# A change to a kernel

A Trainium2 kernel in raw Bass. Each change is traced through the code before it is run; then its result is given, and at the end why.

## The inputs

From the reference program:

~~~python
D_MODEL = 1024
BATCH = 1
SEQ = 256
DEPTH = 2
CHUNK = 64
HEAD_DIM = 128
MIX_WIDTH = D_MODEL
RET_WIDTH = MIX_WIDTH // 2
SB_WIDTH = MIX_WIDTH - RET_WIDTH
N_RET_HEADS = RET_WIDTH // HEAD_DIM
N_SB_HEADS = SB_WIDTH // HEAD_DIM
D_FF = ((8 * D_MODEL // 3 + 255) // 256) * 256
SB_BLOCK = 128
ROPE_BASE = 10000.0
EPS = 1e-6
IN_WIDTHS = (RET_WIDTH, RET_WIDTH, RET_WIDTH, RET_WIDTH, SB_WIDTH, SB_WIDTH, SB_WIDTH)
IN_WIDTH = sum(IN_WIDTHS)
IN_SPLITS = tuple(int(c) for c in np.cumsum(IN_WIDTHS)[:-1])
GRID_W = 64
CTX_LEN = 256
N_MOD = 9
D_FF_2 = int(math.ceil(8 * D_MODEL / 3 / 128)) * 128
FFN_RES = 0.5
NEG_INF = -1e30
A_WIDTH = D_MODEL // 4
A_HEADS = 4
A_HEAD_DIM = A_WIDTH // A_HEADS
CHUNK_2 = 128
B_WIDTH = D_MODEL // 2
B_HEADS = 4
B_V_DIM = B_WIDTH // B_HEADS
B_QK_DIM = B_V_DIM // 2
C_WIDTH = D_MODEL // 4
C_HEAD_DIM = 64
C_HEADS = C_WIDTH // C_HEAD_DIM
C_KV_HEADS = 2
C_GROUP = C_HEADS // C_KV_HEADS
WINDOW = 128
BLK = 128
W_UV_A = 2 * A_WIDTH
def setup_inputs(seed=0):
    out = dict(first_inputs(seed))
    for name, value in second_inputs(seed + 1).items():
        if name != "x":
            out[name + "_2"] = value
    return out
def setup_inputs(seed=0):
    import zlib
    import numpy as np
    out = dict(_drawn_inputs(seed))
    spreads = {}
    factors = {'ret_norm_g': 5.776,
     'sb_norm_g': 3.325,
     'norm2_g': 3.087,
     'final_g': 2.813,
     'norm_pre_2': 4.546,
     'norm_post_2': 5.186,
     'gmlp_v_gain_2': 25.357,
     'gmlp_b_s_2': 73.425,
     'diff_subln_2': 200.0,
     'swa_sink_2': 8.0}
    for name, (base, spread) in spreads.items():
        noise = np.random.default_rng([zlib.crc32(name.encode()), seed]).standard_normal(out[name].shape)
        drawn = base * np.exp(spread * noise) if base else spread * noise
        out[name] = __import__('jax').numpy.asarray(drawn.astype(out[name].dtype))
    for name, factor in factors.items():
        out[name] = (out[name] * factor).astype(out[name].dtype)
    return out
~~~

## The kernel

This version passes the check below. Parts that the changes do not touch are left out, as marked.

~~~python
from collections import Counter
from contextlib import ExitStack
import math
import concourse.bass as bass
from concourse import mybir
F32 = mybir.dt.float32
F32R = mybir.dt.float32r
ALU = mybir.AluOpType
ACT = mybir.ActivationFunctionType
AX_X = mybir.AxisListType.X
P = 128
D = 1024
# ... lines 13 to 15 left out
DEPTH = 2
# ... lines 17 to 26 left out
HEADS = 8
# ... lines 28 to 35 left out
LEAD, TRAIL = 0, 1
# ... lines 37 to 42 left out
def wide_tiles(s, c, st):
    if across(s, c):
        return []
    if s["kind"] == "mix" and s["tt"] == 2 and s["cols"][c] < 2:
        return s["tall"][0] + s["tall"][1] if st == TRAIL else []
    return s["wide"][st]
def plan():
# ... lines 50 to 54 left out
        last = l == DEPTH - 1
# ... lines 56 to 60 left out
    for i, s in enumerate(subs):
# ... lines 62 to 71 left out
        s["tall"] = [[0], [1]] if s["tt"] == 2 else [[2, 3], [0, 1]]
# ... lines 73 to 92 left out
SUBS, N_UNITS = plan()
def progress():
    done, taken, share = {}, {}, {}
    count = tiles = 0
    for s in SUBS:
# ... lines 98 to 118 left out
def mod_plan():
# ... lines 120 to 126 left out
    for i, g in ((1, 0), (3, 1)):
        s = SUBS[i]
        chunks = [s["u_wide"] + 4 * c + 3 for c in range(1, s["chunks"])]
        host(g, lead_passes(s, chunks, [2, 1] * 4 + [2, 2]), s["u_wide"] + 41)
    for i, g in ((4, 2), (6, 4), (7, 6)):
        first = SUBS[i]["u_wide"] + 4
# ... lines 133 to 144 left out
def weight_units():
    out = []
    for s in SUBS:
# ... lines 148 to 153 left out
def jobs_of(s):
    tiles = (2, 3, 0, 1) if s["tt"] == 4 else (0, 1)
    out = [("B", hg, t) for hg in range(4) for t in tiles]
    for there in ([(2, 3), (0, 1)] if s["tt"] == 4 else [(0, 1)]):
        out += [("C", hg, t) for hg in (4, 5) for t in there]
# ... lines 159 to 165 left out
TURNED = [{0: 0, 1: 1, 5: 2, 9: 3, 13: 4, 17: 5}, {0: 0, 1: 1, 3: 2, 5: 3, 8: 4, 9: 5}]
# ... lines 167 to 172 left out
def turned_before(l, j):
    return sum(step <= j for step in TURNED[l])
# ... lines 175 to 178 left out
def build(nc, a, out):
    ctx = ExitStack()
    with ctx:
        cursor = [max(nc.sbuf_base + 31, 16512) // 32 * 32]
        places = {}
        def at(name, shape, dt, offset):
            return nc.alloc_sbuf_tensor_at(name, shape, dt, offset=offset)
        def region(name, size):
            places[name] = cursor[0]
            cursor[0] += (size + 31) // 32 * 32
            assert cursor[0] <= nc.sbuf_usable_end, (name, cursor[0])
            return places[name]
        def sb(name, shape, dt=F32):
            return at(name, shape, dt, region(name, 4 * math.prod(shape[1:])))
        raw = sb("raw", [P, RING, UNIT])
        whi = sb("whi", [P, RING, UNIT], F32R)
        wlo = sb("wlo", [P, RING, UNIT], F32R)
        x = sb("x", [P, 4, D])
        ahi = sb("ahi", [P, 1024], F32R)
        alo = sb("alo", [P, 1024], F32R)
        rows = sb("rows", [P, 4, D])
        r_m = region("m", 16384)
        mraw = at("mraw", [P, 4, 2, CH], F32, r_m)
        macc = at("macc", [P, 2, 4, CH], F32, places["rows"])
        prob = at("prob", [P, 2, 2, 512], F32, r_m)
        vsq = at("vsq", [P, 4, 256], F32, r_m + 8192)
        ws = at("ws", [P, 4, P], F32, r_m + 12288)
        wmask = at("wmask", [P, 2, 256], F32, r_m + 14336)
        r_x = region("xs", 32768)
        xhi = at("xhi", [P, KD, 512], F32R, r_x)
        xlo = at("xlo", [P, KD, 512], F32R, r_x + 16384)
        xhi1 = at("xhi1", [P, KD, 256], F32R, r_x)
        xlo1 = at("xlo1", [P, KD, 256], F32R, r_x + 8192)
        es = at("es", [P, 4, 384], F32, r_x + 16384)
        wts = at("wts", [P, 4, 384], F32, r_x + 22528)
# ... lines 214 to 221 stand in the diff
        proj1 = at("proj1", [P, 2, 3584], F32, r_h)
        rope1 = at("rope1", [P, 2, D], F32, r_h + 28672)
        mixT1 = at("mixT1", [P, KD, 256], F32, r_h + 36864)
        proj2 = at("proj2", [P, 4, 2560], F32, r_h)
        rope2 = at("rope2", [P, 2, 512], F32, r_h + 40960)
        r_g = region("g", 8192)
        sgate = at("sgate", [P, 4, 256], F32, r_g)
        pgate = at("pgate", [P, 2, 512], F32, r_g)
        wT = at("wT", [P, 2, 2, 512], F32, r_g)
        hrow = at("hrow", [P, 4, 256], F32, r_g + 4096)
# ... lines 232 to 239 stand in the diff
        ones = sb("ones", [P, P])
        r_stick = region("stick", 2048)
        tri = at("tri", [P, P], F32, r_stick)
        future = at("future", [P, 384], F32, r_stick + 512)
        vgain = at("vgain", [P, DEPTH, 256], F32, r_stick)
        cs2 = sb("cs2", [P, 2, 2, 64])
        cols = sb("cols", [P, 15, KD])
        post = sb("post", [P, 6, KD])
        zero = sb("zero", [P, 1])
        bmod = sb("bmod", [P, DEPTH, N_MOD * KD])
        cT = sb("cT", [P, KD, 2])
        mrow = sb("mrow", [P, CH])
        unit_col = sb("unit_col", [P, 2, 32])
        modT = sb("modT", [P, DEPTH, N_MOD * KD, 2])
        bcol = sb("bcol", [P, DEPTH, 4])
        acol = sb("acol", [P, 2, KD])
        gcol = sb("gcol", [P, 2, KD])
        mixcol = sb("mixcol", [P, KD])
        lamw = at("lamw", [P, DEPTH, 4, 64], F32, places["rows"] + 12288)
        lprod = at("lprod", [P, DEPTH, 2, 64], F32, places["rows"] + 8192)
        lsum = sb("lsum", [P, DEPTH, 2])
        nlam = sb("nlam", [P, DEPTH])
        sink = sb("sink", [P, DEPTH, 4])
        nsink = sb("nsink", [P, DEPTH, 4])
        sq = sb("sq", [P, 4])
        sqy = sb("sqy", [P, 4, 2])
        ms = sb("ms", [P, 16])
# ... lines 267 to 278 left out
        ps = ctx.enter_context(nc.psum_tensor("ps", [P, 8 * BANK], F32))
        def bank(b, lo=0, hi=BANK):
            return ps[:, BANK * b + lo:BANK * b + hi]
        def sem(name):
            return ctx.enter_context(nc.semaphore(name))
# ... lines 284 to 306 left out
        chunk_taken = sem("chunk_taken")
# ... lines 308 to 311 left out
        gate_done = sem("gate_done")
        hT_done = sem("hT_done")
        c_silu = sem("c_silu")
        sq_done = sem("sq_done")
        sqy_halves = sem("sqy_halves")
        z_halves = sem("z_halves")
        ms_ready = sem("ms_ready")
        rstd_ready = sem("rstd_ready")
        rstd_first = sem("rstd_first")
        xn_ready = sem("xn_ready")
        tr_ready = sem("tr_ready")
        f_ready = sem("f_ready")
        f_act = sem("f_act")
        xhi_ready = sem("xhi_ready")
        xs_ready = sem("xs_ready")
        y_ready = sem("y_ready")
        x_ready = sem("x_ready")
        cols_ready = sem("cols_ready")
        gains_stored = sem("gains_stored")
        grow_ready = sem("grow_ready")
        dve_link = sem("dve_link")
        act_link = sem("act_link")
        pool_link = sem("pool_link")
        lam_ready = sem("lam_ready")
        lexp_ready = sem("lexp_ready")
        rope_done = sem("rope_done")
        rg_done = sem("rg_done")
# ... lines 339 to 345 stand in the diff
        s_ready = sem("s_ready")
        exponent_ready = sem("exponent_ready")
        w_ready = sem("w_ready")
        v_ready = sem("v_ready")
        o_copied = sem("o_copied")
        v_scaled = sem("v_scaled")
        mixed_ready = sem("mixed_ready")
        g_copied = sem("g_copied")
        gelu_done = sem("gelu_done")
        max_ready = sem("max_ready")
        exp_ready = sem("exp_ready")
        prob_ready = sem("prob_ready")
        wT_ready = sem("wT_ready")
        wT_copied = sem("wT_copied")
        mix_ready = sem("mix_ready")
        mixT_dve = sem("mixT_dve")
        mixT_act = sem("mixT_act")
        gains = nc.dram_tensor("gains", (2, D), F32).ap()
        n_small, n_late, n_block2 = 3, 4, 4
        LATE_AT = {6: ("cs1", cs1), 8: ("tri", tri), 9: ("future", future), 12: ("rmask", rmask)}
        BLOCK2_AT = {20: ("bmod", bmod), 22: ("cs2", cs2), 23: ("post", post), 24: ("bcol", bcol)}
        CTX_AT = SUBS[3]["u_wide"] + 16
        block = ctx.enter_context(nc.Block())
        def accumulator(q):
            return macc
        def c_n1(l):
            return l
# ... lines 373 to 403 left out
        PASS_OF = {number: DONE[key] for key, number in SHARE.items()}
        RSTD_AT, count = {(0, LEAD): 1, (0, TRAIL): 2}, 2
        for s in SUBS[:-1]:
            count += {"ffn": 0, "ret": 2, "mix": 2 + s["tt"] // 2}[s["kind"]]
            for st in (LEAD, TRAIL):
                count += len(s["tall"][st]) if s["blk"] == 2 else 2 * (s["i"] == 2 * DEPTH - 1 and st == TRAIL)
                count += len(SUBS[s["i"] + 1]["wide"][st])
# ... lines 411 to 417 left out
        X_AT, count = {}, 0
        for s in SUBS:
            for st in (LEAD, TRAIL):
                for t in s["tall"][st]:
                    count += 1
                    X_AT[s["i"], t] = count
                    if s["i"] == 2 * DEPTH - 1:
                        count += 1
                        X_AT["final", t] = count
        X_LAST = [X_AT[len(SUBS) - 1, t] for t in (0, 1)]
        @block.sync
        def _(sp):
# ... lines 430 to 441 left out
            def load_mods(u):
                if u == SUBS[6]["u_wide"] + 2:
                    sp.wait_ge(a_split, SUBS[6]["a0"])
# ... lines 445 to 452 left out
            def constant(name, dst, sem_, broadcast=False):
                src = a[name].partition_broadcast(P) if broadcast else a[name]
                sp.dma_start(dst[tuple([slice(None)] * len(dst.shape))], src).then_inc(sem_, 16)
# ... lines 456 to 467 left out
            for u in range(RING, N_UNITS):
# ... lines 469 to 480 left out
                if u == SUBS[2 * DEPTH]["u_wide"]:
                    sp.wait_ge(a_split, SUBS[2 * DEPTH - 2]["a0"] + 1)
                    constant("vgain", vgain, vgain_landed, True)
            for t in range(2):
                sp.wait_ge(x_ready, X_LAST[t])
# ... lines 486 to 488 left out
        def _(pe):
            n = Counter()
            pe.sem_inc(hT_done, LEAD4)
            def mm(o, lhsT, rhs, start, stop):
                return nc.tensor.matmul(o, lhsT, rhs, start=start, stop=stop, skip_group_check=True)
            def before_the_end(s):
                return 2 if s["blk"] == 1 else 3
            def transposes_in(s, st, which=(0, 1)):
# ... lines 497 to 500 left out
                for i, t in enumerate(tiles):
# ... lines 502 to 505 left out
                    elif s["i"]:
                        pe.wait_ge(x_ready, X_AT[s["i"] - 1, t])
# ... lines 508 to 516 left out
            def mod_sum(q):
# ... lines 518 to 521 left out
                for i in range(parts):
                    for j in range(4):
                        last = mm(ps[32 * j:32 * j + 32, 2 * BANK:3 * BANK], unit_col[:, i, :], accumulator(q)[:, i, j, :],
# ... lines 525 to 547 left out
            def wide_pass(s, c, st):
                tiles = wide_tiles(s, c, st)
                nt = len(s["wide"][st])
                for u in range(4 if tiles else 0):
                    unit = s["u_wide"] + 4 * c + u
                    slot = unit % RING
                    if s["i"] == 2 * DEPTH and c == 0 and st == LEAD and u == 0:
                        pe.wait_ge(x_ready, X_AT[s["i"] - 1, 0])
                    if s["i"] == 2 * DEPTH and c == 0 and st == LEAD and u == before_the_end(s):
                        pe.wait_ge(x_ready, X_AT[s["i"] - 1, 1])
# ... lines 558 to 576 left out
                    for kk in range(2):
# ... lines 578 to 585 left out
                        for i, t in enumerate(tiles):
                            o = bank(wide_bank(s, c, st, i))
                            xh = operand(s)[0][:, k, P * t:P * t + P]
                            mm(o, xh, hi, k == 0, False)
                            mm(o, xh, lo, False, False)
# ... lines 591 to 597 left out
                    for k in (2 * u, 2 * u + 1):
                        hi = whi[:, slot, CH * (k % 2):CH * (k % 2) + CH]
                        for i, t in enumerate(tiles):
                            xl = operand(s)[1][:, k, P * t:P * t + P]
                            last = mm(bank(wide_bank(s, c, st, i)), xl, hi, False, k == KD - 1)
# ... lines 603 to 614 left out
            def across_pass(s, c):
                for u in range(4):
# ... lines 617 to 619 left out
                    for kk in range(2):
                        k = 2 * u + kk
                        for pair in range(2):
# ... lines 623 to 629 left out
                            for part, b in enumerate(pair_banks(q)):
                                c0 = CH * kk + 256 * part + P * pair
                                hi, lo = (w[:, slot, c0:c0 + P] for w in (whi, wlo))
                                mm(bank(b), hi, xhi[:, k, :], k == 0, False)
                                mm(bank(b), hi, xlo[:, k, :], False, False)
                                last = mm(bank(b), lo, xhi[:, k, :], False, k == KD - 1)
# ... lines 636 to 650 left out
            def tall_pass(s, nxt, g, st):
                tiles = s["tall"][st]
# ... lines 653 to 669 left out
                for k, which in turns:
# ... lines 671 to 693 left out
                    for i in which:
                        ah = ahi[:, w * aslot + P * i:w * aslot + P * i + P]
                        for h in range(2):
                            hi, lo = (v[:, slot, CH * h:CH * h + CH] for v in (whi, wlo))
                            o = bank(tall_bank(st, i) + h)
                            mm(o, ah, hi, k == 0, False)
                            mm(o, ah, lo, False, False)
                    pe.wait_ge(a_split, SHARE[unit, st] + 1)
                    for i in which:
                        al = alo[:, w * aslot + P * i:w * aslot + P * i + P]
                        for h in range(2):
                            last = mm(bank(tall_bank(st, i) + h), al, whi[:, slot, CH * h:CH * h + CH], False, final)
# ... lines 706 to 713 left out
            def tall(s, nxt):
# ... lines 715 to 719 left out
            def lead_units(s, i, group):
                for k in group:
# ... lines 722 to 725 left out
                    ah, al = (v[:, 256 * aslot + P * i:256 * aslot + P * i + P] for v in (ahi, alo))
                    for h in range(2):
                        hi, lo = (v[:, slot, CH * h:CH * h + CH] for v in (whi, wlo))
                        o = bank(tall_bank(LEAD, i) + h)
                        mm(o, ah, hi, k == 0, False)
                        mm(o, ah, lo, False, False)
                        last = mm(o, al, hi, False, False)
                    if i == 0:
                        last.then_inc(unit_done, 1)
            def attention1(s, c, slot):
                l = s["l"]
                def transposes(p):
# ... lines 738 to 740 left out
                    if p >= 2:
                        pe.wait_ge(qkT_copied, g - 1)
# ... lines 743 to 747 left out
                    for i, c0 in enumerate((q0, k0)):
# ... lines 749 to 751 left out
                    last.then_inc(qkT_ready, 1)
                def scores(p):
                    g = 8 * l + p
                    pe.wait_ge(qkT_copied, g + 1)
# ... lines 756 to 760 left out
                    mm(bank(b, 0, 256), qkT[:, s_, 256:384], qkT[:, s_, 0:256], True, True)
                    mm(bank(b, 256, 384), qkT[:, s_, 384:512], qkT[:, s_, 128:256], True, True).then_inc(z_ready, 1)
                def suffix_sums(p):
# ... lines 764 to 771 left out
                    mm(bank(b, 0, 256), tri[:, :], es[:, p, 0:256], True, False)
                    mm(bank(b, 128, 256), ones[:, :], es[:, p, 256:384], False, True)
                    mm(bank(b, 256, 384), tri[:, :], es[:, p, 256:384], True, True).then_inc(s_ready, 1)
                def values(i):
# ... lines 776 to 783 left out
                    if i % 4 < 2:
                        pe.wait_ge(qkT_copied, 8 * l + i + 3)
# ... lines 786 to 788 left out
                    mm(bank(b, 0, P), w[:, 0:P], proj1[:, 0, c0:c0 + P], True, True)
                    mm(bank(b, P, 2 * P), w[:, P:2 * P], proj1[:, 0, c0:c0 + P], True, False)
                    mm(bank(b, P, 2 * P), w[:, 2 * P:3 * P], proj1[:, 1, c0:c0 + P], False, True).then_inc(v_ready, 1)
# ... lines 792 to 807 left out
                        values(slot)
            def mix_transposes1(s, pairs, b0):
                l = s["l"]
                for pair in pairs:
                    if pair >= 2:
                        pe.wait_ge(mix_ready, n["mix"] + 2)
                        pe.wait_ge(chunk_taken, LEAD4 + TAKEN[s["i"], 5, pair - 2])
                        b = b0
                    else:
                        pe.wait_ge(mix_ready, n["mix"] + 4)
                        pe.wait_ge(o_copied, 8 * l + 8)
                        pe.wait_ge(z_taken, 8 * l + 8)
                        b = b0 + pair
                    for kk in range(2):
                        for t in range(2):
                            o = bank(b, 256 * kk + 128 * t, 256 * kk + 128 * t + 128)
                            last = nc.tensor.transpose(o, rows[:, t, P * (2 * pair + kk):P * (2 * pair + kk + 1)], ident[:, :])
                    last.then_inc(tr_ready, 1)
            def mix_transposes2(rows_of, pair, b):
                for kk in range(2):
                    for i in range(2):
                        t = (2 + i if rows_of == LEAD else i) if n["context"] else i
                        o = bank(b, 256 * kk + 128 * i, 256 * kk + 128 * i + 128)
                        last = nc.tensor.transpose(o, rows[:, t, P * (2 * pair + kk):P * (2 * pair + kk + 1)], ident[:, :])
                last.then_inc(tr_ready, 1)
            def turn_heads(s, hg, j):
                l = s["l"]
# ... lines 835 to 840 stand in the diff
                    pe.wait_ge(o_copied, HEADS * DEPTH + J0[l] + j - 3)
                q0 = QB + P * hg if hg < 4 else QC + P * (hg - 4)
                k0 = KB + P * hg if hg < 4 else KC
                for b, c0, tiles in ((7, q0, s["tt"]), (6, k0, 4)):
                    for t in range(tiles):
                        last = nc.tensor.transpose(bank(b, P * t, P * t + P), proj2[:, t, c0:c0 + P], ident[:, :])
                last.then_inc(qkT_ready, 1)
            def step2(s, j):
                l = s["l"]
                jobs = jobs_of(s)
                jj = J0[l]
# ... lines 852 to 857 stand in the diff
                        pe.wait_ge(exp_ready, jj + same[-1] + 1)
                    elif b == 0:
                        pe.wait_ge(chunk_taken, LEAD4 + TAKEN[s["i"], s["chunks"] - 1, LEAD])
# ... lines 861 to 871 stand in the diff
                    if kind == "B":
                        pe.wait_ge(prob_ready, jj + i + 1)
                    else:
                        pe.wait_ge(exp_ready, jj + i + 1)
                    if i:
                        pe.wait_ge(wT_copied, jj + i)
                    pe.wait_ge(qkT_copied, HEADS * DEPTH + 6 * l + turned_before(l, j))
                    tiles = 4 if t < 2 else 2
                    for m in range(1 if kind == "B" else 2):
                        b, at0 = (6, 256 * m) if tiles == 2 else ((6, (5, 3)[l])[m], 0)
                        if b == 5:
                            pe.wait_ge(chunk_taken, all_taken(s))
                        for k in range(tiles):
                            last = nc.tensor.transpose(bank(b, at0 + P * k, at0 + P * k + P), prob[:, i % 2, m, P * k:P * k + P],
                                                       ident[:, :])
                    last.then_inc(wT_ready, 1)
                def values(i):
                    kind, hg, t = jobs[i]
# ... lines 890 to 896 stand in the diff
                        for k, kt in enumerate(tiles):
                            last = mm(bank(7, 64 * m, 64 * m + width), wT[:, i % 2, m, P * k:P * k + P],
                                      proj2[:, kt, c0:c0 + width], k == 0, k == len(tiles) - 1)
                    last.then_inc(v_ready, 1)
                if j < len(jobs):
                    scores(j)
                if 0 <= j - 2 < len(jobs):
                    prob_transposes(j - 2)
                if 0 <= j - 3 < len(jobs):
                    values(j - 3)
            def gmlp(s, tiles, b):
                pe.wait_ge(ws_landed, 32 * (s["l"] + 1))
                n["vs"] += 1
                pe.wait_ge(v_scaled, n["vs"])
                if n["vs"] > 1:
                    pe.wait_ge(g_copied, n["vs"] - 1)
                for h in range(4):
                    last = mm(bank(b, P * h, P * h + P).rearrange("p (t c) -> p t c", t=2), ws[:, h, :],
                              proj2[:, tiles[0]:tiles[0] + 2, 256 + 64 * h:256 + 64 * h + 64], True, True)
                last.then_inc(mixed_ready, 1)
            def mixer2(s):
                l = s["l"]
                n["context"] = s["tt"] == 4
                for j in steps_left(s):
                    step2(s, j)
                    if l == 0:
                        if j == 22:
# ... lines 924 to 956 left out
            for s in SUBS:
# ... lines 958 to 960 left out
                tall(s, SUBS[s["i"] + 1] if s["i"] + 1 < len(SUBS) else None)
# ... lines 962 to 968 left out
        def _(act):
# ... lines 970 to 975 left out
            def split_hi(u):
# ... lines 977 to 980 left out
                nc.scalar.copy(whi[:, slot, :], raw[:, slot, :]).then_inc(hi_done, 1)
            def share_hi(s, k, st):
                src = hid if s["kind"] == "ffn" else (mixT1 if s["kind"] == "ret" else mixT2)
                tiles = s["tall"][st]
# ... lines 985 to 992 left out
                nc.scalar.copy(ahi[:, w * aslot:w * aslot + w], src[:, row, P * tiles[0]:P * tiles[0] + w]).then_inc(a_hi_done, 1)
            def operand_hi(s, st, trail=None, splits=True):
# ... lines 995 to 1000 left out
                if nt == 2:
# ... lines 1002 to 1009 left out
                    def high(k):
# ... lines 1011 to 1014 left out
                        nc.scalar.copy(xhi[:, k, at0:at0 + w], fbuf[:, 256 * (k % 4):256 * (k % 4) + 256]).then_inc(xhi_ready, 1)
# ... lines 1016 to 1025 left out
                    if trail:
                        square_x(trail["tall"][TRAIL][0], X_AT[trail["i"], trail["tall"][TRAIL][0]])
# ... lines 1028 to 1032 left out
                    if trail:
                        t = trail["tall"][TRAIL][0]
# ... lines 1035 to 1037 left out
                        square_x(trail["tall"][TRAIL][1], X_AT[trail["i"], trail["tall"][TRAIL][1]])
                    n["tr"] += 4
                    return
                def high4(b, ready, value):
                    act.wait_ge(ready, value)
                    nc.scalar.copy(operand(s)[0][:, 4 * b:4 * b + 4, at0:at0 + w],
# ... lines 1044 to 1063 left out
            def square_x(t, value):
                if value:
                    act.wait_ge(x_ready, value)
                nc.scalar.activation(rows[:, t, :], x[:, t, :], ACT.Square, scale=D ** -0.5,
                                     accum_out=sq[:, t:t + 1]).then_inc(sq_done, 1)
            def square_tile(s, st, i):
                tiles = s["tall"][st]
# ... lines 1071 to 1082 left out
            def square_y(s, st):
                for i in range(len(s["tall"][st])):
                    square_tile(s, st, i)
            def turn(s, nxt, st):
                tiles = nxt["wide"][st]
                if s is not None and s["tt"] == 4:
                    if st == LEAD:
                        square_tile(s, LEAD, 1)
                        square_x(tiles[1], X_AT[s["i"], tiles[1]])
# ... lines 1092 to 1105 left out
                elif s["i"] == 2 * DEPTH - 1:
                    if st == LEAD:
                        square_x(0, X_AT[s["i"], 0])
                        split_hi(nxt["u_wide"])
                        split_hi(nxt["u_wide"] + 1)
                        square_x(0, X_AT["final", 0])
                        split_hi(nxt["u_wide"] + 2)
                        return
                    square_x(1, X_AT[s["i"], 1])
# ... lines 1115 to 1117 left out
                    square_x(1, X_AT["final", 1])
                elif s["tt"] == 2 and nxt["tw"] == 2:
                    square_x(tiles[0], X_AT[s["i"], tiles[0]])
# ... lines 1121 to 1123 left out
                else:
                    if st == LEAD:
                        split_hi(nxt["u_wide"])
                    square_x(tiles[0], X_AT[s["i"], tiles[0]])
                    square_x(tiles[1], X_AT[s["i"], tiles[1]])
# ... lines 1129 to 1143 left out
            def hidden_out(s, c, st):
                for i, t in enumerate(wide_tiles(s, c, st)):
# ... lines 1146 to 1148 left out
                    nc.scalar.copy(hid[:, 2 * c:2 * c + 2, P * t:P * t + P], src).then_inc(chunk_taken, 1)
# ... lines 1150 to 1175 left out
            def proj_out(s, c, st):
# ... lines 1177 to 1180 left out
                for i, t in enumerate(tiles):
# ... lines 1182 to 1185 left out
                    elif s["kind"] == "mix":
                        nc.scalar.copy(dst[:, t, c0:c0 + CH], src).then_inc(chunk_taken, 1)
# ... lines 1188 to 1259 left out
            def tall(s):
                for g, group in enumerate(s["groups"]):
                    for st in (LEAD, TRAIL):
# ... lines 1263 to 1267 left out
                        if by_tile(s, g) and st == TRAIL:
# ... lines 1269 to 1271 left out
                            square_x(s["tall"][LEAD][0], X_AT[s["i"], s["tall"][LEAD][0]])
# ... lines 1273 to 1283 left out
                        if st == TRAIL and early(s, g):
                            operand_hi(SUBS[s["i"] + 1], LEAD, splits=False)
            def attention1(s, c):
                l = s["l"]
                def qk_copy(p):
                    g = 8 * l + p
                    act.wait_ge(qkT_ready, g + 1)
                    if p >= 2:
                        act.wait_ge(z_ready, g - 1)
                    nc.scalar.copy(qkT[:, p % 2, :], bank((2, 7)[p % 2])).then_inc(qkT_copied, 1)
# ... lines 1294 to 1306 left out
                def output(i):
                    act.wait_ge(v_ready, 8 * l + i + 1)
                    h = STICK_FIRST[i]
                    nc.scalar.copy(rows[:, 0:2, P * h:P * h + P],
# ... lines 1311 to 1345 left out
                    share_hi(s, 3, LEAD)
                    proj_out(s, 6, TRAIL)
                    for k in range(4):
                        share_hi(s, k, TRAIL)
                    mix_out1(s, 1)
                    n["tr"] += 4
                    n["mixT"] += 2
                    act.wait_ge(mixT_dve, n["mixT"])
                    act.wait_ge(mixT_act, n["mixT"])
            def mix_out1(s, pair):
                act.wait_ge(tr_ready, n["tr"] + (2, 4)[pair == 1])
                for kk in range(2):
                    k = 2 * pair + kk
                    last = nc.scalar.activation(mixT1[:, k, :], bank({3: 5, 1: 3}[pair], 256 * kk, 256 * kk + 256), ACT.Copy,
                                                scale=cols[:, c_mix1(s["l"]), k:k + 1])
                last.then_inc(mixT_act, 1)
            def mix_out2(s, st, pair, b):
                at0 = P * s["wide"][st][0] if s["tt"] == 4 else 0
                for kk in range(2):
                    k = 2 * pair + kk
                    last = nc.scalar.activation(mixT2[:, k, at0:at0 + 256], bank(b, 256 * kk, 256 * kk + 256),
                                                ACT.Copy, scale=mixcol[:, k:k + 1])
                last.then_inc(mixT_act, 1)
            def heads_turned(s, j):
                l = s["l"]
                if j in TURNED[l]:
                    hg = TURNED[l][j]
# ... lines 1373 to 1380 stand in the diff
                jj = J0[l]
                scale = 64 ** -0.5
                if not turned:
                    heads_turned(s, j)
                def prob_out(i):
                    kind, hg, t = jobs[i]
                    act.wait_ge(wT_ready, jj + i + 1)
                    if i >= 2:
                        act.wait_ge(v_ready, HEADS * DEPTH + jj + i - 1)
                    w = 512 if t < 2 else 256
                    if kind == "C" and w == 256:
                        nc.scalar.copy(wT[:, i % 2, :, 0:256],
                                       bank(6).rearrange("p (m c) -> p m c", m=2)).then_inc(wT_copied, 1)
                        return
                    for m in range(1 if kind == "B" else 2):
                        last = nc.scalar.copy(wT[:, i % 2, m, 0:w], bank((6, (5, 3)[l])[m], 0, w))
                    last.then_inc(wT_copied, 1)
                def exponentials(i):
                    kind, hg, t = jobs[i]
                    act.wait_ge(max_ready, jj + i + 1)
                    if i >= 2:
                        act.wait_ge(wT_ready, jj + i - 1)
                    w, b = 512 if t < 2 else 256, score_banks(l, i)
                    for m in range(2):
                        last = nc.scalar.activation(prob[:, i % 2, m, 0:w], bank(b + m, 0, w), ACT.Exp,
                                                    bias=nb[:, i % 2, m:m + 1], scale=scale, accum_out=den[:, i % 2, m:m + 1])
                    if kind == "C":
                        for m in range(2):
                            head = 2 * m + hg - 4
# ... lines 1410 to 1467 left out
            for st in (LEAD, TRAIL):
                turn(None, SUBS[0], st)
# ... lines 1470 to 1473 left out
            for i, s in enumerate(SUBS):
# ... lines 1475 to 1479 left out
                tall(s)
                for st in (LEAD, TRAIL):
                    if i + 1 < len(SUBS):
                        turn(s, SUBS[i + 1], st)
# ... lines 1484 to 1486 left out
        def _(dve):
# ... lines 1488 to 1492 left out
            def split_lo(u):
                slot = u % RING
                dve.wait_ge(hi_done, u + 1)
                nc.vector.tensor_tensor(wlo[:, slot, :], raw[:, slot, :], whi[:, slot, :].bitcast(F32),
                                        ALU.subtract).then_inc(w_split, 1)
                modulation(u - RING - 1)
                if u >= SUBS[2 * DEPTH]["u_wide"]:
                    mod_pieces(u)
            def mod_pieces(u):
                for p, after in enumerate(PIECE_UNIT):
# ... lines 1503 to 1533 left out
            def modulation(u):
                if u in SUM_AT:
                    mod_rows_out(SUM_AT[u])
                if u in COLS_AT:
                    mod_out(COLS_AT[u])
                    if COLS_AT[u] == LATE_GATE:
                        dve.wait_ge(mod_taken, LATE_GATE + 1)
                        gate_columns(SUBS[6]).then_inc(gate_ready, 1)
# ... lines 1542 to 1553 left out
            def operand_lo(s, st, trail=None, launch=False, splits=True):
# ... lines 1555 to 1560 left out
                if nt == 2:
# ... lines 1562 to 1568 left out
                    def low(k):
# ... lines 1570 to 1572 left out
                        nc.vector.tensor_tensor(xlo[:, k, at0:at0 + w], fbuf[:, 256 * (k % 4):256 * (k % 4) + 256],
                                                xhi[:, k, at0:at0 + w].bitcast(F32), ALU.subtract).then_inc(xs_ready, 1)
# ... lines 1575 to 1585 left out
                    if trail:
                        mean_square(trail["tall"][TRAIL][0])
# ... lines 1588 to 1597 left out
                    if trail:
                        mean_square(trail["tall"][TRAIL][1])
# ... lines 1600 to 1606 left out
                def low4(b):
                    dve.wait_ge(xhi_ready, n["xhi"] + b + 1)
                    xh, xl = (v[:, 4 * b:4 * b + 4, at0:at0 + w] for v in operand(s))
                    nc.vector.tensor_tensor(xl, fbuf[:, 512 * b:512 * b + 512].rearrange("p (k c) -> p k c", k=4),
                                            xh.bitcast(F32), ALU.subtract).then_inc(xs_ready, 1)
# ... lines 1612 to 1623 left out
                else:
# ... lines 1625 to 1637 left out
                    if st == LEAD and s["i"]:
                        add_y1(SUBS[s["i"] - 1], TRAIL)
# ... lines 1640 to 1644 left out
            def add_y1(s, st):
                t = s["tall"][st][0]
                dve.wait_ge(unit_done, DONE[s["u_tall"] + s["k"] - 1, st])
                b = tall_bank(st, 0)
                nc.vector.tensor_tensor(x[:, t, :], x[:, t, :], ps[:, BANK * b:BANK * b + D], ALU.add).then_inc(x_ready, 1)
            def out_tile(s, st, i):
                tiles = s["tall"][st]
# ... lines 1652 to 1667 left out
            def add_tile(s, st, i):
                t = s["tall"][st][i]
                dve.wait_ge(z_halves, 2 * n["z"])
                rstd_wait()
                nc.vector.scalar_tensor_tensor(x[:, t, :], rows[:, t, :], rstd[:, t:t + 1], x[:, t, :],
                                               ALU.mult, ALU.add).then_inc(x_ready, 1)
            def normed_tile(s, st, i):
                t = s["tall"][st][i]
                dve.wait_ge(x_ready, X_AT[s["i"], t])
                normed_row(t)
            def add_y2(s, st):
                for i in range(len(s["tall"][st])):
                    out_tile(s, st, i)
                for i in range(len(s["tall"][st])):
                    add_tile(s, st, i)
            def turn(s, nxt, st):
# ... lines 1684 to 1706 left out
                elif s["i"] == 2 * DEPTH - 1:
                    def final_norm(t):
                        dve.wait_ge(grow_ready, 16)
                        rstd_wait()
                        dve.wait_ge(x_ready, X_AT[s["i"], t])
                        nc.vector.scalar_tensor_tensor(x[:, t, :], x[:, t, :], rstd[:, t:t + 1], grow[:, 0, :],
                                                       ALU.mult, ALU.mult).then_inc(x_ready, 1)
# ... lines 1714 to 1727 left out
                    dve.wait_ge(x_ready, X_AT["final", 1])
                    normed_row(1)
                else:
                    add_y2(s, st)
                    for t in tiles:
                        mean_square(t)
                        dve.wait_ge(x_ready, X_AT[s["i"], t])
# ... lines 1735 to 1753 left out
            def share_lo(s, k, st):
                src = hid if s["kind"] == "ffn" else (mixT1 if s["kind"] == "ret" else mixT2)
                tiles = s["tall"][st]
# ... lines 1757 to 1760 left out
                nc.vector.tensor_tensor(alo[:, w * aslot:w * aslot + w], src[:, row, P * tiles[0]:P * tiles[0] + w],
                                        ahi[:, w * aslot:w * aslot + w].bitcast(F32), ALU.subtract).then_inc(a_split, 1)
# ... lines 1763 to 1809 left out
            def tall(s, nxt):
                for g, group in enumerate(s["groups"]):
# ... lines 1812 to 1815 left out
                    for st in (LEAD, TRAIL):
# ... lines 1817 to 1820 left out
                        if by_tile(s, g) and st == TRAIL:
# ... lines 1822 to 1827 left out
                            mean_square(s["tall"][LEAD][0])
# ... lines 1829 to 1839 left out
            def attention1(s, c, u=0):
# ... lines 1841 to 1855 left out
                def exponent(p):
                    dve.wait_ge(s_ready, 4 * l + p + 1)
                    nc.vector.tensor_tensor(zs[:, p, :], zs[:, p, :], bank((3, 6)[p % 2], 0, 384),
                                            ALU.subtract).then_inc(exponent_ready, 1)
# ... lines 1860 to 1880 left out
                def normed(h0, t):
                    for h in range(h0, h0 + 4):
                        r, i = rows[:, t, P * h:P * h + P], place(h, t)
                        if h0 == 0:
                            last = nc.vector.tensor_scalar(r, r, mv[:, i, 0:1], rstdh[:, i:i + 1], ALU.subtract, ALU.mult)
# ... lines 1886 to 1968 left out
                link(nc.vector.tensor_reduce(ms[:, i0:i0 + 8], vsq[:, tiles[0]:tiles[0] + 2, :].rearrange("p t (h c) -> p (t h) c", h=4),
                                             AX_X, ALU.add))
                nc.vector.tensor_scalar(ms[:, i0:i0 + 8], ms[:, i0:i0 + 8], 1.0 / 64, EPS, ALU.mult, ALU.add).then_inc(ms_ready, 1)
            def gmlp_scale(s, tiles):
                l = s["l"]
                rstd_wait()
                dve.wait_ge(vgain_landed, 16)
                for t in tiles:
                    for h in range(4):
                        v = proj2[:, t, 256 + 64 * h:256 + 64 * h + 64]
                        last = nc.vector.scalar_tensor_tensor(v, v, rstd[:, 4 * t + h:4 * t + h + 1],
                                                              vgain[:, l, 64 * h:64 * h + 64], ALU.mult, ALU.mult)
                last.then_inc(v_scaled, 1)
            def gmlp_out(s, tiles, b):
                n["mixed"] += 1
                dve.wait_ge(mixed_ready, n["mixed"])
                for i, t in enumerate(tiles):
                    for h in range(4):
                        at0 = P * h + 64 * i
                        last = nc.vector.scalar_tensor_tensor(rows[:, t, 64 * h:64 * h + 64], bank(b, at0, at0 + 64),
                                                              bcol[:, s["l"], h:h + 1], proj2[:, t, 64 * h:64 * h + 64],
                                                              ALU.add, ALU.mult)
                last.then_inc(g_copied, 1)
            def step2(s, j, unit=None):
                l, tt = s["l"], s["tt"]
                jobs = jobs_of(s)
                jj = J0[l]
# ... lines 1996 to 2008 stand in the diff
                    b, w = score_banks(l, i), 512 if t < 2 else 256
                    z = ps[:, BANK * b:BANK * b + 2 * BANK].rearrange("p (m c) -> p m c", m=2)
                    if kind == "C" and t < 2:
                        dve.wait_ge(ws_landed, 32 * (l + 1))
                        link(nc.vector.tensor_tensor(z[:, :, 0:256], z[:, :, 0:256],
                                                     wmask[:, t, :].unsqueeze(1).broadcast_to([P, 2, 256]), ALU.add))
                    link(nc.vector.tensor_reduce(mx[:, i % 2, :], z[:, :, 0:w], AX_X, ALU.max))
                    if kind == "B":
                        nc.vector.tensor_scalar(nb[:, i % 2, :], mx[:, i % 2, :], -scale, None, ALU.mult).then_inc(max_ready, 1)
                    else:
                        nc.vector.scalar_tensor_tensor(nb[:, i % 2, :], mx[:, i % 2, :], -scale, nsink[:, l, hg - 4:4:2],
                                                       ALU.mult, ALU.min).then_inc(max_ready, 1)
                def weights(i):
                    kind, hg, t = jobs[i]
                    dve.wait_ge(exp_ready, jj + i + 1)
                    w, d, r = 512 if t < 2 else 256, den[:, i % 2, :], rden[:, i % 4, :]
                    if kind == "B":
                        p0, p1 = prob[:, i % 2, 0, 0:w], prob[:, i % 2, 1, 0:w]
                        link(nc.vector.reciprocal(r, d))
                        link(nc.vector.scalar_tensor_tensor(ratio[:, :], r[:, 1:2], nlam[:, l:l + 1], d[:, 0:1], ALU.mult, ALU.mult))
                        nc.vector.scalar_tensor_tensor(p0, p1, ratio[:, 0:1], p0, ALU.mult, ALU.add).then_inc(prob_ready, 1)
                    else:
                        link(nc.vector.tensor_tensor(d, d, esink[:, i % 2, :], ALU.add))
                        nc.vector.reciprocal(r, d).then_inc(prob_ready, 1)
                def output(i):
                    kind, hg, t = jobs[i]
                    dve.wait_ge(v_ready, HEADS * DEPTH + jj + i + 1)
                    dve.wait_ge(prob_ready, jj + i + 1)
                    r = rden[:, i % 4, :]
                    if kind == "B":
                        nc.vector.tensor_scalar(rows[:, t, 256 + P * hg:256 + P * hg + P], bank(7, 0, P), r[:, 0:1], None,
                                                ALU.mult).then_inc(o_copied, 1)
                    else:
                        dst = rows[:, t, 768:1024].rearrange("p (m g c) -> p m g c", m=2, g=2)[:, :, hg - 4, :]
                        nc.vector.tensor_tensor(dst, bank(7, 0, P).rearrange("p (m c) -> p m c", m=2),
                                                r.unsqueeze(2).broadcast_to([P, 2, 64]), ALU.mult).then_inc(o_copied, 1)
                def head_stats(i):
                    kind, hg, t = jobs[i]
                    dve.wait_ge(o_copied, HEADS * DEPTH + jj + i + 1)
                    nc.vector.bn_stats(stats[:, i, :], rows[:, t, 256 + P * hg:256 + P * hg + P]).then_inc(dve_link, 1)
# ... lines 2049 to 2058 left out
                def normed(g):
                    rstd_wait()
                    for i in range(half * g, half * g + half):
                        kind, hg, t = jobs[i]
                        r = rows[:, t, 256 + P * hg:256 + P * hg + P]
# ... lines 2064 to 2104 left out
            def whole(s, jobs_done=0):
                dve.wait_ge(dve_link, n["link"])
                if jobs_done:
                    dve.wait_ge(o_copied, HEADS * DEPTH + J0[s["l"]] + jobs_done)
# ... lines 2109 to 2194 left out
            for st in (LEAD, TRAIL):
                turn(None, SUBS[0], st)
# ... lines 2197 to 2202 left out
            link(nc.vector.tensor_tensor(nlam[:, :], lsum[:, :, 1], lsum[:, :, 0], ALU.subtract))
            for l in range(DEPTH):
                link(nc.vector.tensor_scalar(nlam[:, l:l + 1], nlam[:, l:l + 1], -LAM_INIT[l], None, ALU.add))
            for i, s in enumerate(SUBS):
                nxt = SUBS[i + 1] if i + 1 < len(SUBS) else None
# ... lines 2208 to 2216 left out
                tall(s, nxt)
# ... lines 2218 to 2223 left out
        def _(pool):
# ... lines 2225 to 2236 left out
            def gain_rows(s):
# ... lines 2238 to 2244 left out
                if s["i"] == 2 * DEPTH:
                    pool.wait_ge(x_ready, X_AT["final", 1])
                else:
                    pool.wait_ge(x_ready, X_AT[s["i"] - 1, SUBS[s["i"] - 1]["tall"][TRAIL][-1]])
# ... lines 2249 to 2254 left out
            def gain_rows_in(s, streams):
                pool.wait_ge(gains_stored, 16 * n["g"])
                if s["kind"] == "mix":
                    pool.wait_ge(z_ready, HEADS * DEPTH + J0[s["l"]] + len(jobs_of(s)))
# ... lines 2259 to 2305 left out
            for st in (LEAD, TRAIL):
                inverse_roots(SUBS[0]["wide"][st])
            for i, s in enumerate(SUBS):
                nxt = SUBS[i + 1] if i + 1 < len(SUBS) else None
# ... lines 2310 to 2330 left out
                for st in (LEAD, TRAIL):
                    if s["tt"] == 4:
                        for i, t in enumerate(s["tall"][st]):
# ... lines 2334 to 2336 left out
                    if s["blk"] == 2:
                        inverse_roots(s["tall"][st])
# ... lines 2339 to 2342 left out
def shape_constants():
# ... lines 2344 to 2374 left out
    keys = np.arange(256)
    c["wmask"] = np.stack([np.where(np.abs(q[t][:, None] - keys[None, :]) <= WINDOW, 0.0, NEG) for t in range(2)], 1).astype(f)
# ... lines 2377 to 2431 left out
~~~

## The check

Each version is built for the chip and then run in the instruction-level simulator with its race detector on. The run must end, and the outputs must be finite and agree with the reference within bounds. A version can fail by a data race, a semaphore race, a deadlock, NaN or inf, wrong values, a read of memory that it has not written, or a refusal by the build. The simulator fills memory that was never written with NaN and refuses most reads of bytes that still belong to an earlier tile.

## Change 1, to the kernel above

~~~diff
--- before.py
+++ after.py
@@ -214,8 +214,7 @@
         qkT = at("qkT", [P, 2, 512], F32, r_x + 28672)
         zs = at("zs", [P, 4, 384], F32, places["rows"] + 8192)
         mixT2 = at("mixT2", [P, KD, 512], F32, r_x)
-        kThi = at("kThi", [P, 2, 512], F32R, places["ahi"])
-        kTlo = at("kTlo", [P, 2, 512], F32R, places["alo"])
+        kT = at("kT", [P, 2, 512], F32, places["ahi"])
         r_h = region("h", 45056)
         hid = at("hid", [P, KF, 512], F32, r_h)
         squares = at("squares", [P, 4, 1024], F32, r_h)
@@ -232,8 +231,7 @@
         fbuf = at("fbuf", [P, 1024], F32, r_g + 4096)
         r_row = region("grow", 8192)
         grow = at("grow", [P, 2, D], F32, r_row)
-        qThi = at("qThi", [P, 2, 512], F32R, r_row)
-        qTlo = at("qTlo", [P, 2, 512], F32R, r_row + 4096)
+        qT = at("qT", [P, 2, 512], F32, r_row)
         rmask = at("rmask", [P, 4, 384], F32, r_row)
         cs1 = at("cs1", [P, 2, 2, P], F32, r_row + 6144)
         ident = sb("ident", [P, P])
@@ -339,7 +337,7 @@
         qkT_ready = sem("qkT_ready")
         qkT_copied = sem("qkT_copied")
         z_ready = sem("z_ready")
-        qk_hi = sem("qk_hi")
+        q_turned = sem("q_turned")
         z_taken = sem("z_taken")
         l_ready = sem("l_ready")
         lm_ready = sem("lm_ready")
@@ -835,6 +833,7 @@
                 pe.wait_ge(rope_done, 4 * DEPTH + 10 * l + (6, 6, 8, 8, 10, 10)[hg])
                 if hg:
                     pe.wait_ge(qkT_copied, HEADS * DEPTH + 6 * l + hg)
+                    pe.wait_ge(q_turned, 6 * l + hg)
                 if j >= 3:
                     pe.wait_ge(wT_copied, J0[l] + j - 2)
                 if j >= 4:
@@ -852,6 +851,7 @@
                 def scores(j):
                     kind, hg, t = jobs[j]
                     pe.wait_ge(qkT_copied, HEADS * DEPTH + 6 * l + hg + 1)
+                    pe.wait_ge(q_turned, 6 * l + hg + 1)
                     b = score_banks(l, j)
                     same = [i for i in range(j) if score_banks(l, i) == b]
                     if same:
@@ -861,11 +861,10 @@
                     elif b == 4:
                         pe.wait_ge(chunk_taken, LEAD4 + TAKEN[s["i"], s["chunks"] - 2, TRAIL])
                     keys = (0, 512) if t < 2 else (256, 512)
-                    for p, (q, key) in enumerate(((qThi, kThi), (qThi, kTlo), (qTlo, kThi))):
-                        for m in range(2):
-                            part = slice(64 * m, 64 * m + 64)
-                            last = mm(bank(b + m, 0, keys[1] - keys[0]), q[part, hg % 2, P * t:P * t + P],
-                                      key[part, hg % 2, keys[0]:keys[1]], p == 0, p == 2)
+                    for m in range(2):
+                        part = slice(64 * m, 64 * m + 64)
+                        last = mm(bank(b + m, 0, keys[1] - keys[0]), qT[part, hg % 2, P * t:P * t + P],
+                                  kT[part, hg % 2, keys[0]:keys[1]], True, True)
                     last.then_inc(z_ready, 1)
                 def prob_transposes(i):
                     kind, hg, t = jobs[i]
@@ -890,7 +889,7 @@
                     pe.wait_ge(wT_copied, jj + i + 1)
                     if i:
                         pe.wait_ge(o_copied, HEADS * DEPTH + jj + i)
-                    pe.wait_ge(qkT_copied, HEADS * DEPTH + 6 * l + turned_before(l, j))
+                    pe.wait_ge(q_turned, 6 * l + turned_before(l, j))
                     tiles = (0, 1, 2, 3) if t < 2 else (2, 3)
                     for m, (c0, width) in enumerate([(VB + P * hg, P)] if kind == "B" else [(VC, 64), (VC + 64, 64)]):
                         pe.wait_ge(chunk_taken, taken_at(s, c0))
@@ -1373,8 +1372,7 @@
                     if hg == 0:
                         act.wait_ge(x_ready, X_AT[s["i"] - 1, SUBS[s["i"] - 1]["tall"][TRAIL][-1]])
                     act.wait_ge(qkT_ready, HEADS * DEPTH + 6 * l + hg + 1)
-                    nc.scalar.copy(qThi[:, hg % 2, 0:P * s["tt"]], bank(7, 0, P * s["tt"])).then_inc(qk_hi, 1)
-                    nc.scalar.copy(kThi[:, hg % 2, :], bank(6)).then_inc(qk_hi, 1)
+                    nc.scalar.copy(qT[:, hg % 2, 0:P * s["tt"]], bank(7, 0, P * s["tt"])).then_inc(q_turned, 1)
             def step2(s, j, turned=False, columns=None):
                 l = s["l"]
                 jobs = jobs_of(s)
@@ -1996,13 +1994,10 @@
                 scale = 64 ** -0.5
                 half = 2 * tt
                 def low_heads(hg):
-                    w = P * tt
-                    dve.wait_ge(qk_hi, 12 * l + 2 * hg + 1)
-                    nc.vector.tensor_tensor(qTlo[:, hg % 2, 0:w], bank(7, 0, w), qThi[:, hg % 2, 0:w].bitcast(F32),
-                                            ALU.subtract)
-                    dve.wait_ge(qk_hi, 12 * l + 2 * hg + 2)
-                    nc.vector.tensor_tensor(kTlo[:, hg % 2, :], bank(6), kThi[:, hg % 2, :].bitcast(F32),
-                                            ALU.subtract).then_inc(qkT_copied, 1)
+                    if hg == 0:
+                        dve.wait_ge(x_ready, X_AT[s["i"] - 1, SUBS[s["i"] - 1]["tall"][TRAIL][-1]])
+                    dve.wait_ge(qkT_ready, HEADS * DEPTH + 6 * l + hg + 1)
+                    nc.vector.tensor_copy(kT[:, hg % 2, :], bank(6)).then_inc(qkT_copied, 1)
                 def maxima(i):
                     kind, hg, t = jobs[i]
                     dve.wait_ge(z_ready, HEADS * DEPTH + jj + i + 1)
~~~

### Trace

1. Hunks in order.
 - Allocation: `kThi` at `ahi` and `kTlo` at `alo` become one F32 `kT` at `ahi`, 2*512*4 = 4096 bytes per partition.
 - `qThi`/`qTlo` become `qT` F32 at `r_row`, 4096 bytes.
 - Semaphore `qk_hi` becomes `q_turned`.
 - PE `turn_heads` gains a `q_turned` wait for hg > 0. PE `scores` gains a `q_turned` wait, and its three F32R passes become one F32 pass. PE `values` swaps its `qkT_copied` wait for `q_turned`.
 - ACT copies only bank 7 into `qT`.
 - DVE `low_heads` drops two subtracts and two `qk_hi` waits. It gains an `x_ready` wait at hg 0, a `qkT_ready` wait and a copy of bank 6 into `kT`.

2. Space. `ahi` is `[P, 1024]` F32R, 4096 bytes, so `kT` fills it exactly. `grow` is `[P, 2, D]`, 8192 bytes, and `qT` uses its lower half. No region grows and the semaphore count is unchanged. The last slot, `hg % 2 == 1`, ends at element 1024 in both, which is in bounds.

3. Names. Every printed use of `kThi`, `kTlo`, `qThi`, `qTlo` and `qk_hi` is removed. Left-out lines are stated to be untouched; no unseen use is assumed.

4. Counts of `q_turned`. ACT increments once per head group, six per layer (`TURNED[l]` has values 0 to 5 in both layers).
 - Layer 0, hg 0: scores wait for 1, and ACT's first copy gives 1. At hg 3 they wait for 4; at hg 5, for 6.
 - Layer 1, hg 0 waits for 7 and hg 5 for 12, the final count.
 - `turn_heads` with hg=1 waits for 1, meaning group 0 is out of bank 7.
 The old factor 12 for two increments per group correctly becomes 6. Only ACT increments, so no other increment can meet these waits.

5. Counts of `qkT_copied` and `qkT_ready`. DVE still increments `qkT_copied` once per group. PE waits for `HEADS * DEPTH + 6 * l + hg + 1`: 16 from the first block (8 per layer) and then 17 for the first group. DVE now waits for the same `qkT_ready` value as ACT, also 17 first and 28 last. PE increments that on the last transpose, the `kT` half into bank 6. Matmuls complete in program order, so bank 7's transposes are covered too.

6. Does splitting the readers leave bank 7 open? Formerly `qkT_copied` stood for both banks. Now bank 7 is read only by ACT (`q_turned`) and bank 6 only by DVE (`qkT_copied`). Next writers:
 - `turn_heads` writes both banks and waits for both semaphores.
 - `values` writes bank 7 and waits `q_turned, 6 * l + turned_before(l, j)`. In layer 0 at j=3, turned_before is 2 (steps 0 and 1), so both copies are out. At j=5 it is 3, covering the turn of that very step.
 - `prob_transposes` writes bank 6 (and bank 5 or 3) and keeps `qkT_copied`; at j=2 this is 16+2 = 18, so both `kT` copies are done.
 Each writer names the engine that reads its bank. ACT on bank 7 and DVE on bank 6 may overlap, but the banks differ, so no collision arises. The gmlp call at j == 22 and others lie in left-out lines. At j=22 all groups were turned by step 17 and their scores, issued earlier on PE, have waited for both copies.

7. Bank reuse before a turn. At j=5 in layer 0, bank 6 was read by ACT for job j-3=2: `wT_copied, J0 + 3` covers it. Bank 7 was read by DVE for job 1: `o_copied, 16 + J0 + 2` covers jobs 0 and 1, and job 2's values are issued in step 5 after the turn if the turn leads the step. These lines are unchanged, and the new readers are a subset of the old ones.

8. `qT` reuse. Group 2 writes slot 0, which group 0's scores read. Group 0 is jobs 0 to 3 in the four-tile layer. The turn of group 2 at j=5 follows them on PE, and the `qkT_ready` increment comes from a later PE matmul. Both ACT and DVE wait for it, so both writes come after those reads. In layer 1 the group has two jobs, 0 and 1, and group 2 turns at 3. Group 4 turns at 8 while group 2's jobs are 4 and 5. Group 5 turns at 9 and reuses slot 1; group 3's jobs are 6 and 7. All are earlier.

9. The moved access: DVE writes `ahi` bytes, where ACT used to. Earlier owners are ACT's `share_hi` writes, PE's tall reads and DVE's `share_lo` reads. The new wait `x_ready, X_AT[s["i"] - 1, ...tall"][TRAIL][-1]]` follows the residual add of the last trailing tile, which depends on the last tall matmul. PE's `a_split` waits cover `share_lo`, and that in turn covers `share_hi`. The old bytes are therefore free.
 Could DVE wait on itself for ever? The old `low_heads` waited on `qk_hi`, which ACT raised only after the same `x_ready` value; DVE alone raises `x_ready`, so in the passing program that add already precedes the call.

10. Later owners of `ahi`. ACT's `share_hi` of the mixer's tall part overwrites `kT`. PE's scores waited for `qkT_copied`, then raise `z_ready`; DVE maxima raise `max_ready`, and ACT's exponentials wait for it. So both the DVE write and the PE reads precede any ACT work after the last exponentials. Whether a share is issued sooner is in left-out lines, but the same bytes held `kThi` under PE's reads before.

11. `grow`. Pool's gain reload waits `z_ready` for all jobs of the layer. Those scores waited for `q_turned`, so the ACT write is ordered as well. At the start, ACT's hg 0 wait on `x_ready` is kept, and readers of the old gain rows finish before that add. The upper half loses a user only.

12. Deadlock by the new waits? ACT's copy needs `x_ready` and `qkT_ready`; DVE's copy needs the same and no longer needs ACT. Every edge of the new graph was present, directly or through `qk_hi`, in the old one. No cycle can be added.

13. Operand legality. Both `qT` and `kT` slices are F32, partitions 0-63 or 64-127, K=64, M=128, N=512 or 256, output at most one bank. The start partitions of the two operands agree. F32 matmuls with 512 columns stand in `mod_sum`, which fills one bank. The Trainium skill's "TensorE: Matmul & The Clock Gate" page allows 128×512 moving for all dtypes and row tiles at 64. The two row tiles write different banks, `b` and `b + m`, so the row-tile collision does not arise. The DVE copy has one PSUM input and an fp32 SBUF output, which is legal.

14. Values. hi*hi + hi*lo + lo*hi becomes one F32 product with start and stop true for each m; 256-key tiles still use 256:512. Nothing is lost or counted twice. F32 products already serve `attention1`, so precision should not decline.

15. Weighing. No fault was found. The riskiest access is DVE's write of `kT` over `ahi`, closed by `dve.wait_ge(x_ready, X_AT[...])`; next is bank 7 in `values`, closed by `q_turned`. The residual risk sits in left-out lines that may have leaned on `qkT_copied` covering ACT. The forecast is that the version should pass.

Verdict before the run: it passes the check (chance of passing: 90 in 100).

### Result

The version passed the check. It also gave the right result on a Trainium2 chip.

## Why change 1 passed

A near version failed with a data race:

~~~text
PsumBankConflict: PSUM bank conflict (core 0): PE WRITE(ps) and the earlier Activation READ(ps) both use PSUM bank 7, partitions 0-31, and nothing orders them: the earlier instruction is Activation instruction #788 and engine PE is only synchronized with Activation instructions through #787.
Prior Instruction I-16642 : ACT TensorCopy wait:S[qkT_ready]>=19 out=[dt.float32@qT_85_set:[[1024, 128], [1, 512]]] in=[dt.float32@ps_set+3584:[[4096, 128], [1, 512]]]  update:S[q_turned]++1
[cut]
~~~

From that version to this one:

~~~diff
--- before.py
+++ after.py
@@ -834,4 +834,5 @@
                 if hg:
                     pe.wait_ge(qkT_copied, HEADS * DEPTH + 6 * l + hg)
+                    pe.wait_ge(q_turned, 6 * l + hg)
                 if j >= 3:
                     pe.wait_ge(wT_copied, J0[l] + j - 2)
@@ -889,5 +890,5 @@
                     if i:
                         pe.wait_ge(o_copied, HEADS * DEPTH + jj + i)
-                    pe.wait_ge(qkT_copied, HEADS * DEPTH + 6 * l + turned_before(l, j))
+                    pe.wait_ge(q_turned, 6 * l + turned_before(l, j))
                     tiles = (0, 1, 2, 3) if t < 2 else (2, 3)
                     for m, (c0, width) in enumerate([(VB + P * hg, P)] if kind == "B" else [(VC, 64), (VC + 64, 64)]):
~~~

The easiest place to break was bank 7. `turn_heads` transposes q into bank 7 and k into bank 6. DVE formerly read both banks and raised `qkT_copied` last, so that one count covered ACT's reads too, because DVE waited for `qk_hi`. Now ACT alone copies the turned q and raises `q_turned`, while DVE copies the turned k and raises `qkT_copied`. That count no longer says anything about ACT's copy of the same group's q out of bank 7.

The near version kept `qkT_copied` in `values` and had no `q_turned` wait in `turn_heads`. Its message names the ACT copy into `qT` waiting `qkT_ready>=19`, which is 16+0+2+1: layer 0, group 2, turned at j=5. A PE write to bank 7 was unordered with it. The PE write is not named. Likely it is `values(2)`, issued in that same step, since `scores` does not wait for group 2 until j=8.

In this version `values` waits `q_turned, 6 * l + turned_before(l, j)`, which is 3 at j=5, so that copy is finished. `turn_heads` waits `q_turned, 6 * l + hg` before it overwrites bank 7. The rule that two engines on one bank and quadrant must be ordered comes from the message and the Trainium skill's PSUM page. The counts come from the code.

The trace in hindsight. The forecast was right, by the real cause. Step 6 decided it: `values` at j=3 waits for 2 and at j=5 for 3, and both recount correctly. Its words "bank 7 is read only by ACT" and bank 6 "only by DVE" are false. DVE `output` also reads `bank(7, 0, P)`, ordered by `o_copied`, and ACT `prob_out` reads bank 6, ordered by `wT_copied`. Step 7 does cover those readers.

Steps 9 to 11 lean on left-out lines for the earlier and later owners of `ahi` and `grow`, and step 6 leaves the gmlp bank open. The pass settles these doubts for this run, and step 14's single F32 product stayed within bounds.

To carry over. When one engine's reads of two PSUM banks are divided between two engines, check that every later writer of each bank is ordered after the reads of the engine that now reads it, by a wait on that engine's semaphore (as in `values` here) or by earlier waits that already cover those reads, including a writer issued in the same step.
